# A change to a kernel

A Trainium2 kernel in Tile. Each change is traced through the code before it is run; then its result is given, and at the end why.

## The inputs

From the reference program:

~~~python
D_MODEL = 1024
BATCH = 1
SEQ = 512
DEPTH = 1
GRID_W = 64
CTX_LEN = 256
F_GROUP_W = 128
F_WIDTH = D_MODEL // 2
F_GROUPS = F_WIDTH // F_GROUP_W
D_INNER = (3 * D_MODEL) // 2
SSD_HEAD_DIM = 64
SSD_HEADS = D_INNER // SSD_HEAD_DIM
SSD_GROUPS = 4
D_STATE = 128
CONV_W = 3
CHUNK = 128
CONV_CH = D_INNER + 2 * SSD_GROUPS * D_STATE
N_BRANCH = 2
P_IN = F_WIDTH + D_INNER + CONV_CH + 2 * SSD_HEADS + N_BRANCH * D_MODEL
N_EXPERTS = 16
EC_FACTOR = 2
EXPERT_FF = D_MODEL
N_MOD = 6
RMS_EPS = 1e-6
kernel_name = "hybrid_fnet_ssd_ec_moe_dit_block"
_drawn_inputs = setup_inputs
def setup_inputs(seed: int = 0) -> dict:
    key = jax.random.key(seed)
    ks = jax.random.split(key, 32)
    nrm = lambda k, shape, s: jax.random.normal(k, shape, jnp.float32) * s
    L = DEPTH
    dt0 = jnp.exp(jax.random.uniform(ks[12], (L, 2, SSD_HEADS), jnp.float32, np.log(1e-3), np.log(1e-1)))
    return {
        'x': nrm(ks[0], (BATCH, SEQ, D_MODEL), 1.0),
        'c': nrm(ks[1], (BATCH, D_MODEL), 1.0),
        'ctx': nrm(ks[2], (BATCH, CTX_LEN, D_MODEL), 1.0),
        'c_ctx': nrm(ks[3], (D_MODEL,), 1.0),
        'w_mod': nrm(ks[4], (L, D_MODEL, N_MOD * D_MODEL), 0.5 * D_MODEL ** -0.5),
        'b_mod': nrm(ks[5], (L, N_MOD * D_MODEL), 0.02),
        'norm_mix_pre': 1.0 + nrm(ks[6], (L, D_MODEL), 0.05),
        'norm_mix_post': 1.0 + nrm(ks[7], (L, D_MODEL), 0.05),
        'norm_ffn_pre': 1.0 + nrm(ks[8], (L, D_MODEL), 0.05),
        'norm_ffn_post': 1.0 + nrm(ks[9], (L, D_MODEL), 0.05),
        'w_in': nrm(ks[10], (L, D_MODEL, P_IN), D_MODEL ** -0.5),
        'conv_w': nrm(ks[11], (L, CONV_W, CONV_CH), CONV_W ** -0.5),
        'conv_b': nrm(ks[13], (L, CONV_CH), 0.02),
        'dt_bias': dt0 + jnp.log(-jnp.expm1(-dt0)),
        'a_log': jnp.log(jax.random.uniform(ks[14], (L, 2, SSD_HEADS), jnp.float32, 1.0, 16.0)),
        'd_skip': 1.0 + nrm(ks[15], (L, SSD_HEADS), 0.1),
        'ssd_norm': 1.0 + nrm(ks[16], (L, D_INNER), 0.05),
        'w_fourier': nrm(ks[17], (L, F_WIDTH, D_MODEL), F_WIDTH ** -0.5),
        'w_ssd_out': nrm(ks[18], (L, D_INNER, D_MODEL), D_INNER ** -0.5),
        'b_gate': nrm(ks[19], (L, N_BRANCH, D_MODEL), 0.1),
        'w_out': nrm(ks[20], (L, D_MODEL, D_MODEL), D_MODEL ** -0.5),
        'w_router': nrm(ks[21], (L, D_MODEL, N_EXPERTS), D_MODEL ** -0.5),
        'w_e_gate': nrm(ks[22], (L, N_EXPERTS, D_MODEL, EXPERT_FF), D_MODEL ** -0.5),
        'w_e_up': nrm(ks[23], (L, N_EXPERTS, D_MODEL, EXPERT_FF), D_MODEL ** -0.5),
        'w_e_down': nrm(ks[24], (L, N_EXPERTS, EXPERT_FF, D_MODEL), EXPERT_FF ** -0.5),
    }
def setup_inputs(seed=0):
    import zlib
    import numpy as np
    out = dict(_drawn_inputs(seed))
    spreads = {}
    factors = {'c_ctx': 2.756, 'norm_ffn_post': 3.822}
    for name, (base, spread) in spreads.items():
        noise = np.random.default_rng([zlib.crc32(name.encode()), seed]).standard_normal(out[name].shape)
        drawn = base * np.exp(spread * noise) if base else spread * noise
        out[name] = __import__('jax').numpy.asarray(drawn.astype(out[name].dtype))
    for name, factor in factors.items():
        out[name] = (out[name] * factor).astype(out[name].dtype)
    return out
~~~

## The kernel

This version passes the check below. Parts that the changes do not touch are left out, as marked.

~~~python
from contextlib import ExitStack
import numpy as np
import concourse.bass as bass
import concourse.tile as tile
from concourse import mybir
from concourse._compat import with_exitstack
F32 = mybir.dt.float32
F32R = mybir.dt.float32r
BF16 = mybir.dt.bfloat16
I32 = mybir.dt.int32
AF = mybir.ActivationFunctionType
ALU = mybir.AluOpType
AX = mybir.AxisListType
P = 128
T = 512
TC = 256
D = 1024
KT = 8
G = 4
HG = 6
NH = 24
NCH = 4
NE = 16
CAP = 64
EPS = 1e-6
NEG = -1e30
_COLS = {}
def _col_layout():
    off = 0
    for name, n in (("gain1", 8), ("bsh1", 8), ("bsc1", 8), ("bmod2", 32), ("post1", 8), ("pre2", 8),
                    ("post2", 8), ("cw0", 20), ("cw1", 20), ("cw2", 20), ("cb", 20), ("ssdn", 12),
                    ("bgate", 16), ("dskip", 12), ("cc", 16)):
        _COLS[name] = (off, n)
        off += n
    return off
_NCOL = _col_layout()
WARM = 36
CUTS = ((0, 1024, 2048), (0, 1024, 2048), (0, 1024, 2048), (0, 512, 1024, 1536, 2048))
WARM0 = (24, 4, 8)
PAT = ["sfsfsfsfsfsfsfss"] * 4
ND = 4 * 258 + 2 * P + 257
def _ap(ap, offset, dims):
    return bass.AP(tensor=ap.tensor, offset=ap.offset + offset, ap=dims)
@with_exitstack
def block_kernel(ctx: ExitStack, tc: tile.TileContext, a: dict, out: bass.AP):
    nc = tc.nc
    sync, act, dve, pool, pe = nc.sync, nc.scalar, nc.vector, nc.gpsimd, nc.tensor
    engines = {e.engine for e in (act, dve, pool, pe)}
    cp = ctx.enter_context(tc.tile_pool(name="const", bufs=1))
    sp = ctx.enter_context(tc.tile_pool(name="slab", bufs=1))
    tp = ctx.enter_context(tc.tile_pool(name="tmp", bufs=2))
    dp = ctx.enter_context(tc.tile_pool(name="dscr", bufs=1, space=bass.MemoryType.DRAM))
    pm = ctx.enter_context(tc.tile_pool(name="pmm", bufs=5, space=bass.MemoryType.PSUM))
    ps = ctx.enter_context(tc.tile_pool(name="psd", bufs=3, space=bass.MemoryType.PSUM))
    def S(name, slot):
        return sp.tile([P, 2048], F32, name=name, tag=f"S{slot}")
    def MM(name):
        return pm.tile([P, 512], F32, name=name, tag="mm")
    def SD(name):
        return ps.tile([P, 512], F32, name=name, tag="sd")
    def R(ap):
        return ap.bitcast(F32R)
    def v(t, off, *dims):
        n = int(np.prod(dims))
        s = t[:, off:off + n]
        if len(dims) == 2:
            return s.rearrange("p (a b) -> p a b", b=dims[1])
        if len(dims) == 3:
            return s.rearrange("p (a b c) -> p a b c", b=dims[1], c=dims[2])
        return s
    def in_order(first, engines=engines):
        ins = nc.cur_bb.bb.instructions
        k = next(k for k in reversed(range(len(ins))) if ins[k] is first)
        last = {}
        for i in ins[k:]:
            if i.engine in engines:
                if i.engine in last:
                    tc.add_manual_dep(i, last[i.engine].name,
                                      mybir.DependencyInfo(mybir.DependencyClass.NoSync, mybir.DependencyReason.DATA),
                                      reason="order")
                last[i.engine] = i
    def hold(begin, anchors):
        for i in nc.cur_bb.bb.instructions[begin:]:
            for a in anchors:
                if i.engine == a.engine:
                    tc.add_manual_dep(i, a.name, mybir.DependencyInfo(mybir.DependencyClass.NoSync, mybir.DependencyReason.DATA),
                                      reason="order")
    cols = cp.tile([P, _NCOL], F32, name="cols")
    def col(name, i=0, n=1):
        o, m = _COLS[name]
        return cols[:, o + i:o + i + n]
    xT = [S(f"xT{i}", i) for i in range(2)]
    for i in range(4):
        sync.dma_start(xT[i // 2][:, 1024 * (i % 2):1024 * (i % 2) + 1024], a["xT"][i // 2][:, 1024 * (i % 2):1024 * (i % 2) + 1024])
        if i == 0:
            sync.dma_start(cols, a["cols"])
    misc = S("misc", 20)
    rowc = misc[:, 1952:2048]
    wmod = []
    wav = []
    def load_wave(j):
        w = S(f"wmod{j}", 5 + j % 3)
        sync.dma_start(w, a["wmod1"][j])
        wmod.append(w)
        w = S(f"wav{j}", 21 + j % 2)[:, 0:640]
        sync.dma_start(w, a["w_wave"][j])
        wav.append(w)
    load_wave(0)
    cT = S("cT", 3)
    sync.dma_start(cT, a["ctxT"])
    sync.dma_start(rowc, a["rowc"])
    mats = cp.tile([P, 2 * P + 64], F32, name="mats")
    ones, ident = mats[:, 0:P], mats[:, P:2 * P]
    iota = mats[:, 2 * P:2 * P + 64]
    dts_ = S("dts", 19)
    U, L, SLs, SUs = [dts_[:, 1536 + P * i:1536 + P * i + P] for i in range(4)]
    pool.memset(ones, 1.0)
    for m, sgn, base, op in ((ident, 1, 0, ALU.is_equal), (U, 1, 0, ALU.is_ge), (L, -1, 0, ALU.is_ge),
                             (SLs, -1, -1, ALU.is_ge), (SUs, 1, -1, ALU.is_ge)):
        pool.affine_select(out=m, in_=ones, pattern=[[sgn, P]], compare_op=op, fill=0.0, base=base,
                           channel_multiplier=-sgn)
    pool.iota(iota, pattern=[[1, 64]], base=0, channel_multiplier=0, allow_small_or_imprecise_dtypes=True)
    Ub = cp.tile([P, P], BF16, name="Ub")
    onesb = cp.tile([P, P], BF16, name="onesb")
    zerob = cp.tile([P, P], BF16, name="zerob")
    pool.memset(zerob, 0.0)
    pool.tensor_copy(Ub, U)
    pool.tensor_copy(onesb, ones)
    sel = cp.tile([P, 2], F32, name="sel")
    dve.tensor_add(sel, ident[:, 0:2], ident[:, 32:34])
    dve.tensor_add(sel, sel, ident[:, 64:66])
    dve.tensor_add(sel, sel, ident[:, 96:98])
    act.activation(misc[:, 1280:1281], ones[:, 0:1], AF.Silu)
    cc = v(misc, 1024, 8, 32)
    pool.memset(cc, 0.0)
    act.activation(cc[:, :, 0:2], col("cc", 0, 16).rearrange("p (k e) -> p k e", e=2), AF.Silu)
    rs = S("rs", 18)
    rtok = cp.tile([P, 4, 6], F32, name="rtok")
    pss = MM("pss")
    prs = MM("prs")
    wc_ps = [SD(f"w0c_{i}") for i in range(2)]
    def rstd_tok(y, ssum, m, t, n):
        dve.tensor_scalar(m, ssum, 1.0 / n, EPS, op0=ALU.mult, op1=ALU.add)
        newton(y, m, t)
    def newton(y, m, t, between=()):
        fill = iter(between)
        def step(f, *args, **kw):
            f(*args, **kw)
            next(fill, lambda: None)()
        def myy():
            if y.shape[-1] == 1:
                step(dve.scalar_tensor_tensor, t, y, m, y, op0=ALU.mult, op1=ALU.mult)
            else:
                step(dve.tensor_mul, t, y, m)
                step(dve.tensor_mul, t, t, y)
        step(dve.tensor_scalar, y.bitcast(I32), m.bitcast(I32), -0.5, float(0x5F1FFFF9), op0=ALU.mult, op1=ALU.add)
        myy()
        step(dve.tensor_scalar, t, t, -0.703952253, 0.703952253 * 2.38924456, op0=ALU.mult, op1=ALU.add)
        step(dve.tensor_mul, y, y, t)
        myy()
        step(dve.tensor_scalar, m, t, 0.375, -1.25, op0=ALU.mult, op1=ALU.add)
        step(dve.tensor_mul, t, t, m)
        dve.scalar_tensor_tensor(y, t, 1.875, y, op0=ALU.add, op1=ALU.mult)
        for f in fill:
            f()
    def bcast_rows(dst, src, n):
        for c in range(n):
            pe.matmul(dst[:, 128 * c:128 * c + 128], lhsT=src[:, c:c + 1].to_broadcast([P, P]), rhs=ident,
                      start=True, stop=True)
    zero = rs[:, 1536:1792].bitcast(BF16)
    pool.memset(rs[:, 1536:1792], 0.0)
    def sum_squares(pss, src, slots, w):
        q = [S(f"sq{w}{i}", slots[i]) for i in range(len(src))]
        sq = [t[:, 1024 * k:1024 * k + 1024] for t in q for k in range(2)]
        n = len(sq) - 1
        for i, p in enumerate(sq):
            act.activation(p, src[i // 2][:, 1024 * (i % 2):1024 * (i % 2) + 1024], AF.Square)
            for h in range(512, w - 1, -256) if w == 256 else (512,):
                dve.tensor_add(p[:, 0:h], p[:, 0:h], p[:, h:2 * h])
            if 0 < i < n:
                dve.tensor_add(sq[0][:, 0:w], sq[0][:, 0:w], p[:, 0:w])
        for c in range(w // 128):
            for k in (0, n):
                pe.matmul(pss[:, c:c + 1], lhsT=sq[k][:, 128 * c:128 * c + 128], rhs=ones[:, 0:1], start=(k == 0), stop=(k == n))
    bsc1p = dts_[:, 1392:1400]
    dve.tensor_scalar_add(bsc1p, col("bsc1", 0, 8), 1.0)
    gps = SD("gps")
    modc = v(dts_, 1400, 8, 4)
    def gemv(j, between=()):
# ... lines 190 to 197 left out
        gsb = tp.tile([P, 256], F32, name=f"gsb{j}", tag="xw")
        act.copy(gsb, gps[:, 0:256])
        for s in range(2):
            pe.matmul(gps[:, 256 + 4 * j + 2 * s:258 + 4 * j + 2 * s], lhsT=gsb[:, 128 * s:128 * s + 128], rhs=sel,
                      start=True, stop=True)
        dve.tensor_scalar_add(modc[:, j, 0:2], gps[:, 256 + 4 * j:258 + 4 * j], col("bsh1", j))
        dve.tensor_scalar(modc[:, j, 2:4], gps[:, 258 + 4 * j:260 + 4 * j], bsc1p[:, j:j + 1], col("gain1", j),
                          op0=ALU.add, op1=ALU.mult)
    rsb = rs[:, 0:768]
    wl_ps = [MM(f"w0_{i}") for i in range(5)]
    def warm(dst, n):
        for _ in range(n):
            pe.matmul(dst, lhsT=zerob, rhs=zerob[:, None, :].to_broadcast([P, 4, P]), start=True, stop=True)
    def split(hi, lo, src):
        act.copy(hi, src)
        dve.tensor_sub(lo, src, hi.bitcast(F32))
    wavs = {}
    def wave_weights(j):
        wavs[j] = S(f"wavs{j}", (8, 9, 17)[j % 3])
        split(R(wavs[j][:, 0:640]), R(wavs[j][:, 640:1280]), wav[j])
    warm(wl_ps[4], 1)
    first = nc.cur_bb.bb.instructions[-1]
    warm(wl_ps[4], WARM0[0])
    sum_squares(pss, xT, (2, 4), 512)
    rstd_tok(rtok[:, 0, 0:4], pss[:, 0:4], rtok[:, 1, 0:4], rtok[:, 2, 0:4], D)
    wave_weights(0)
    gemv(0, (lambda: warm(wl_ps[4], WARM0[1]), lambda: bcast_rows(prs, rtok[:, 0, 0:4], 4),
             lambda: act.copy(rsb[:, 0:512], prs)))
    warm(wl_ps[4], WARM0[2])
    hhi = [S(f"hhi{i}", 10 + i) for i in range(2)]
    hlo = [S(f"hlo{i}", 12 + i) for i in range(2)]
    chi, clo = S("chi", 14), S("clo", 15)
    def HH(kt):
        return R(v(hhi[kt // 4], 512 * (kt % 4), 512))
    def HL(kt):
        return R(v(hlo[kt // 4], 512 * (kt % 4), 512))
    def CH(kt):
        return R(v(chi, 256 * kt, 256))
    def CL(kt):
        return R(v(clo, 256 * kt, 256))
    def make_h(j):
        xs = v(xT[j // 4], 512 * (j % 4), 512)
        dve.tensor_mul(xs, xs, rsb[:, 0:512])
        dve.tensor_scalar(xs, xs, modc[:, j, 2:3], modc[:, j, 0:1], op0=ALU.mult, op1=ALU.add)
        act.copy(HH(j), xs)
        dve.tensor_sub(HL(j), xs, HH(j).bitcast(F32))
    def make_c(j):
# ... lines 245 to 257 left out
        dve.tensor_sub(CL(j), cs, CH(j).bitcast(F32))
    def mm3(dst, wh, wl, kt, hi, lo, nk=KT, start=True, stop=True):
        pe.matmul(dst, lhsT=wh, rhs=hi, start=(kt == 0 and start), stop=False)
        pe.matmul(dst, lhsT=wh, rhs=lo, start=False, stop=False)
        pe.matmul(dst, lhsT=wl, rhs=hi, start=False, stop=(kt == nk - 1 and stop))
    def conv(psum, ct, dst, rows, width):
        with tc.high_priority():
            act.activation(dst, psum, AF.Identity, bias=col("cb", ct), scale=col("cw1", ct))
            d3 = dst.rearrange("p (r w) -> p r w", w=width)
            p3 = psum.rearrange("p (r w) -> p r w", w=width)
            dve.scalar_tensor_tensor(d3[:, :, 1:width], p3[:, :, 0:width - 1], col("cw0", ct), d3[:, :, 1:width],
                                     op0=ALU.mult, op1=ALU.add)
            dve.scalar_tensor_tensor(d3[:, :, 0:width - 1], p3[:, :, 1:width], col("cw2", ct), d3[:, :, 0:width - 1],
                                     op0=ALU.mult, op1=ALU.add)
            act.activation(dst, dst, AF.Silu)
    CT_OF = lambda g, i: g * 3 + i if i < 3 else (12 + g if i == 3 else 16 + g)
    raw = []
    def wtile(idx, slot=None):
        if not raw:
            raw.append(S("raw", 7))
        w = raw[0][:, 1024 * (idx % 2):1024 * (idx % 2) + 1024]
        sync.dma_start(w, a["w_rest"][idx])
        hl = S(f"whl{idx}", (9, 18)[idx % 2] if slot is None else slot)
        with tc.high_priority():
            split(R(hl[:, 0:1024]), R(hl[:, 1024:2048]), w)
        return R(hl[:, 0:1024]), R(hl[:, 1024:2048])
    def proj_tile(idx, lat, ctxp=None):
        whi, wlo = wtile(idx)
        for kt in range(KT):
            wh = whi[:, 128 * kt:128 * kt + 128]
            wl = wlo[:, 128 * kt:128 * kt + 128]
            mm3(lat, wh, wl, kt, HH(kt), HL(kt))
            if ctxp is not None:
                mm3(ctxp, wh, wl, kt, CH(kt), CL(kt))
    A = [S("A0", 16)]
    wc = [wc_ps[i // 2][:, 256 * (i % 2):256 * (i % 2) + 256] for i in range(4)]
    def wave_ctx(j):
        make_c(j)
        for i in range(4):
            wh, wl = R(wavs[j][:, 128 * i:128 + 128 * i]), R(wavs[j][:, 640 + 128 * i:768 + 128 * i])
            mm3(wc[i], wh, wl, j, CH(j), CL(j), start=False, stop=(i % 2 == 1))
# ... lines 299 to 318 left out
    B = [S("B0", 17)]
    def conv_group(g, i, lat, ctxp):
        dst = A[g][:, 512 * i:512 * i + 512] if i < 4 else B[g][:, 0:512]
        conv(lat, CT_OF(g, i), dst, 8, 64)
        for k in range(len(ctxp)):
            j = i + 1 - len(ctxp) + k
            conv(ctxp[k], CT_OF(g, j), B[g][:, 512 + 256 * j:768 + 256 * j], 1, 256)
# ... lines 326 to 335 left out
    for p, hi, lo, n in ((pdt, HH, HL, 512), (pdc, CH, CL, 256)):
        for kt in range(KT):
# ... lines 338 to 340 left out
    with tc.high_priority():
# ... lines 342 to 362 left out
        NT = 6
# ... lines 364 to 379 left out
        for k, (m, lo) in enumerate(((U, 0), (L, 24), (SLs, 0), (SUs, 24))):
# ... lines 381 to 390 left out
        pk = v(pt, 192, 2, 48)
# ... lines 392 to 405 left out
        rowd = dp.tile([2, 96, 128], F32, name="rowd")
        sync.dma_start(rowd.rearrange("d c t -> c d t"), rowsb.rearrange("c (d t) -> c d t", d=2))
    def run(work):
        for _ in work:
            pass
    def ssd(g):
        X = A[g]
# ... lines 413 to 425 left out
        H = lambda d, c: Hs[d][:, 384 * c:384 * c + 384]
        def weighted(w, c, name):
            t = tp.tile([P, 384], F32, name=name, tag="xw")
            dve.tensor_tensor(t.rearrange("p (h q) -> p h q", h=HG),
                              tok(c)[:, 0:384].rearrange("p (h q) -> p h q", h=HG),
                              w[:, :, None].to_broadcast([P, HG, 64]), op=ALU.mult)
            return t
# ... lines 433 to 453 left out
        cb = tp.tile([P, 512], F32, name=f"cb{g}", tag="cb")
# ... lines 455 to 479 left out
        def products(c, parts):
            py = SD(f"py{g}{c}")
            for b, (mk, rb) in enumerate(parts):
                for hb in range(3):
                    h = 3 * b + hb
                    i, j = divmod(h, 2)
                    for k, (l, r) in enumerate(((tok(c), mk), (H(0, c), rb[:, 0]), (H(1, c), rb[:, 1]))):
                        pe.matmul(py[64 * j:64 * j + 64, 128 * i:128 * i + 128], lhsT=l[:, 64 * h:64 * h + 64], rhs=r[:, hb],
                                  start=(k == 0), stop=(k == 2))
            yv = X[:, 0:1536].rearrange("p (i t) -> p i t", i=3)[:, :, 128 * c:128 * c + 128]
            dve.tensor_add(yv, yv, v(py, 0, 3, 128))
# ... lines 491 to 500 left out
    def zgate(g, base):
        for i in range(3):
            p = MM(f"z{g}{i}")
            proj_tile(base + i, p)
            sz = tp.tile([P, 512], F32, name=f"sz{g}{i}", tag="sz")
# ... lines 506 to 508 left out
            sq = tp.tile([P, 512], F32, name=f"sq{g}{i}", tag="sz")
# ... lines 510 to 531 left out
    mod2 = cp.tile([P, 32], F32, name="mod2")
    def mod_cols(ps_):
        for p in ps_:
            w = S(f"wm2_{p}", 21 + p % 2)
            sync.dma_start(w, a["wmod2"][p])
            for s in range(2):
                wv = w[:, 1024 * s:1024 * s + 1024]
                dve.scalar_tensor_tensor(wv, wv, 1.0, crow, op0=ALU.mult, op1=ALU.mult,
                                         accum_out=mod2[:, 2 * p + s:2 * p + s + 1])
    uT = S("uT", 14)
    u3 = v(uT, 0, 4, 512)
    def fourier_in():
        for i in range(4):
            p = MM(f"uf{i}")
            proj_tile(24 + i, p)
            act.copy(u3[:, i], p)
            yield
    def weave(pattern, main, fill):
        for ch in pattern:
            next(main if ch == "s" else fill, None)
        run(main)
        run(fill)
    fills = {}
    def chained(*works):
        for w in works:
            yield from w
# ... lines 558 to 583 left out
    v256 = tp.tile([1, 512], F32, name="v256", tag="sz")
    act.copy(v256, p[0:1, :])
    fh, fl = S("fh", 14), S("fl", 15)
    for g in range(4):
# ... lines 588 to 595 left out
        ta = tp.tile([P, 257], F32, name=f"ta{g}", tag="xw")
        act.copy(ta, pa[:, 0:257])
        ft = tp.tile([P, 512], F32, name=f"ft{g}", tag="cb")
# ... lines 599 to 603 left out
    def gate(idx, j, ba, dst):
        p = MM(f"gt{idx}")
        proj_tile(idx, p)
        act.activation(dst, p, AF.Sigmoid, bias=col("bgate", 8 * ba + j))
# ... lines 608 to 617 left out
    rsty = tp.tile([P, 512], F32, name="rsty", tag="cb")
# ... lines 619 to 627 left out
    SH2, G2 = mod2[:, 8:16], mod2[:, 16:24]
    pmr = SD("pmr")
    pe.transpose(pmr[0:32, 0:128], mod2, ident)
    mrow = tp.tile([32, 128], F32, name="mrow", tag="sz")
    act.copy(mrow, pmr[0:32, 0:128])
    modd = dp.tile([32, 128], F32, name="modd")
# ... lines 634 to 639 left out
    sel16 = cp.tile([P, NE], F32, name="sel16")
# ... lines 641 to 644 left out
    for kt in range(KT):
        pe.matmul(plb[:, 0:NE], lhsT=SH2[:, kt:kt + 1].to_broadcast([P, P]), rhs=wr[:, kt, 0:NE], start=(kt == 0), stop=(kt == KT - 1))
    lb = cp.tile([P, NE], F32, name="lb")
# ... lines 648 to 653 left out
        for kt in range(4):
# ... lines 655 to 662 left out
        act.activation(yv(yh, k), y, AF.Copy, scale=col("ssdn", k))
        dve.scalar_tensor_tensor(yv(yl, k), y, col("ssdn", k), yv(yh, k).bitcast(F32), op0=ALU.mult, op1=ALU.subtract)
    mh, ml = [S("mh0", 16), None], [S("ml0", 0), None]
    h2 = [None, None]
    tv = lambda t, c: t[c // 2][:, 1024 * (c % 2):1024 * (c % 2) + 1024]
    mix0 = [MM(f"mix0{c}") for c in range(NCH)]
    wo0, wo1 = {}, {}
    def mix_step(dst, w, c, kt):
        l, l2 = R(mv(mh, kt)[:, 128 * c:128 * c + 128]), R(mv(ml, kt)[:, 128 * c:128 * c + 128])
        rh, rl = [t[:, 512 * (kt % 2):512 * (kt % 2) + 512] for t in w[kt // 2]]
        pe.matmul(dst, lhsT=l, rhs=rh, start=(kt == 0), stop=False)
        pe.matmul(dst, lhsT=l, rhs=rl, start=False, stop=False)
        pe.matmul(dst, lhsT=l2, rhs=rh, start=False, stop=(kt == KT - 1))
    nxt = [51]
    def next_unit(slot=None):
        nxt[0] += 1
        return wtile(nxt[0] - 1, slot)
# ... lines 680 to 685 left out
        for kt in range(12):
# ... lines 687 to 702 left out
    for kt in (6, 7):
# ... lines 704 to 708 left out
    h2 = [S("h20", 17), S("h21", 19)]
    st = cp.tile([P, 4, 2], F32, name="st")
    affs = cp.tile([P, 2, 2, 32], F32, name="affs")
# ... lines 712 to 714 left out
    ssq = cp.tile([P, 5, 2, 2], F32, name="ssq")
    rsd = cp.tile([P, 5, 2], F32, name="rsd")
    rtmp = cp.tile([P, 2, 2], F32, name="rtmp")
    work, mix1 = {}, {}
    def half(c, n, p):
        junk = tp.tile([P, 512], F32, name=f"jm{c}{n}", tag="sz")
        act.activation(junk, p, AF.Square, scale=D ** -0.5, accum_out=ssq[:, c, 0, n:n + 1])
        h = tv(h2, c)[:, 512 * n:512 * n + 512]
        if n == 0:
            dve.tensor_mul(h, p, G1[:, 0:512])
        else:
            act.copy(h, p)
            pool.tensor_mul(h, h, G1[:, 512:1024])
    def rsqrt(step, lo, hi, between=()):
        y, m, t = rsd[:, step, lo:hi], rtmp[:, 0, lo:hi], rtmp[:, 1, lo:hi]
        dve.scalar_tensor_tensor(m, ssq[:, step, lo:hi, 0], EPS, ssq[:, step, lo:hi, 1], op0=ALU.add, op1=ALU.add)
        newton(y, m, t, between)
    def residual(c):
        x, h = tv(hx, c), tv(h2, c)
        if not work:
            wk = S("wk", 7)
            work.update({i: wk[:, 1024 * (i % 2):1024 * (i % 2) + 1024] for i in range(NCH)})
        for n in range(2):
            sl = slice(512 * n, 512 * n + 512)
            dve.scalar_tensor_tensor(x[:, sl], h[:, sl], rsd[:, c, 0:1], x[:, sl], op0=ALU.mult, op1=ALU.add)
            junk = tp.tile([P, 512], F32, name=f"jx{c}{n}", tag="sz")
            act.activation(junk, x[:, sl], AF.Square, scale=D ** -0.5, accum_out=ssq[:, c + 1, 1, n:n + 1])
    def transposed(c):
        for n in range(2):
            p = SD(f"hTp{c}{n}")
            for k in range(4):
                o = 512 * n + 128 * k
                pe.transpose(p[:, 128 * k:128 * k + 128], tv(hx, c)[:, o:o + 128], ident)
            o = work[c][:, 512 * n:512 * n + 512]
            if n == 0 and c == NCH - 1:
                dve.tensor_copy(o, p)
            else:
                act.copy(o, p)
    lg = {}
    def logits(c):
        lg[c] = MM(f"lg{c}")
        for n in range(2):
            for g in range(4):
                kt = 4 * n + g
                pe.matmul(lg[c][32 * g:32 * g + 32, 0:128], lhsT=wr[:, kt], rhs=work[c][:, 128 * kt:128 * kt + 128],
                          start=(n == 0), stop=(n == 1))
    def summed(c):
        lp = tp.tile([P, 128], F32, name=f"lp{c}", tag="sz")
        act.copy(lp, lg[c][:, 0:128])
        pe.matmul(lg[c][:, 128:128 + NE], lhsT=lp, rhs=sel16, start=True, stop=True)
    def softmax(c):
        def negmax_exp():
            dve.tensor_reduce(st[:, c, 0:1], aff[c], axis=AX.X, op=ALU.max, negate=True)
            act.activation(aff[c], aff[c], AF.Exp, bias=st[:, c, 0:1], accum_out=st[:, c, 1:2])
        return (lambda: dve.scalar_tensor_tensor(aff[c], lg[c][:, 128:128 + NE], rsd[:, c + 1, 1:2], lb, op0=ALU.mult,
                                                 op1=ALU.add),
                negmax_exp,
                lambda: dve.reciprocal(st[:, c, 1:2], st[:, c, 1:2]),
                lambda: dve.tensor_scalar_mul(aff[c], aff[c], st[:, c, 1:2]))
    def by_expert(c):
        k = c % 2
        pe.transpose(lg[c][0:48, 256:384], affs[:, k].rearrange("p h e -> p (h e)")[:, 0:48], ident)
        act.copy(tk[:, 128 * k:128 * k + 128], lg[c][0:48, 256:384])
    def second_norm(c):
        act.activation(tv(h2, c), tv(hx, c), AF.Copy, scale=rsd[:, c + 1, 1:2])
    def second_half(c, lo=0, hi=KT):
        if lo == 0:
            mix1[c] = MM(f"mix1{c}")
        for kt in range(lo, hi):
            mix_step(mix1[c], wo1, c, kt)
    tk = tp.tile([48, 256], F32, name="tk", tag="cb")
    best = tp.tile([48, 65], F32, name="best", tag="xw")
    pool.memset(best[:, 0:1], 2.0)
    for c in range(NCH):
        half(c, 0, mix0[c])
    first = tc.nc.cur_bb.bb.instructions[-1]
    second_half(0)
    half(0, 1, mix1[0])
# ... lines 793 to 815 left out
    transposed(2)
    wp = MM("wp")
    warm(wp, 3)
    summed(1)
# ... lines 820 to 828 left out
    f1[1]()
    nop = lambda: None
    rsqrt(4, 1, 2, (nop, f2[0], f2[1], f1[2], f1[3]))
    logits(3)
# ... lines 833 to 851 left out
    b2 = tp.tile([NE, 2, 65], F32, name="b2", tag="sz")
    dve.tensor_copy(b2[:, 0], best[32:48])
    dve.tensor_tensor(b2[:, 1], best[0:NE], b2[:, 0, 64::-1], op=ALU.min)
    thr = cp.tile([NE, 1], F32, name="thr")
    dve.tensor_reduce(thr, b2[:, 1], axis=AX.X, op=ALU.max)
    dg = cp.tile([NE, NE], F32, name="dg")
    dve.tensor_scalar_mul(dg, ident[0:NE, 0:NE], thr)
    pv = SD("pv")
    pe.matmul(pv[:, 0:NE], lhsT=ones[0:NE, :], rhs=dg, start=True, stop=True)
    first = nc.cur_bb.bb.instructions[-1]
    ge = cp.tile([P, 4, 2, NE], BF16, name="ge")
    gv = ge.rearrange("p (h k) s e -> p h k s e", k=2)
    vb = pv[:, None, None, 0:NE].to_broadcast([P, 2, 2, NE])
    dve.tensor_tensor(gv[:, :, :, 0], affv, vb, op=ALU.is_gt)
    dve.tensor_tensor(gv[:, :, :, 1], affv, vb, op=ALU.is_equal)
    ppos = SD("ppos")
    pe.matmul(ppos[:, 0:128], lhsT=zerob, rhs=zerob, start=True, stop=False)
    for c in range(NCH):
        for k in range(c + 1):
            pe.matmul(ppos[:, 32 * c:32 * c + 32], lhsT=Ub if k == c else onesb, rhs=ge[:, k].rearrange("p a e -> p (a e)"),
                      start=False, stop=False)
    for k in range(NCH):
        pe.matmul(v(ppos, 0, 4, 2, NE)[:, :, 1], lhsT=onesb, rhs=ge[:, k, 0][:, None, :].to_broadcast([P, 4, NE]),
                  start=False, stop=(k == NCH - 1))
    warm(wp, 6)
    in_order(first, {pe.engine})
    slot = cp.tile([P, 4, NE], F32, name="slot")
    sl2 = tp.tile([P, 4, 2, NE], F32, name="sl2", tag="sz")
    dve.tensor_tensor(sl2, v(ppos, 0, 4, 2, NE), ge, op=ALU.mult)
    dve.scalar_tensor_tensor(slot, sl2[:, :, 0], -1.0, sl2[:, :, 1], op0=ALU.add, op1=ALU.add)
    acc = None
    wnames = ("w_eg", "w_eu", "w_ed")
    FIRST = (21, 22, 23, 8, 10, 11, 12, 13, 14, 16, 0, 3, 9, 4, 6, 5, 1, 2, 20, 21, 22, 8, 23)
    RING = (10, 11, 12, 13, 14, 16, 0, 3, 4, 1, 2, 20, 21, 22, 23)
    ring = [0]
    def ring_tile(name):
        i = ring[0]
        ring[0] += 1
        return S(name, FIRST[i] if i < len(FIRST) else RING[(i - len(FIRST)) % len(RING)])
    def weights(kind, q):
        tiles = {}
        for k in range(4):
            if kind == "w_eu" and q == NE // 2 - 1 and k == 2:
                G3.append(ring_tile("g3")[:, 0:1024])
                for n in range(2):
                    p = SD(f"g3{n}")
                    bcast_rows(p, mod2[:, 24 + 4 * n:28 + 4 * n], 4)
                    act.copy(G3[0][:, 512 * n:512 * n + 512], p)
            for e in range(2):
                tiles[k, e] = ring_tile(f"{kind}{q}{k}{e}")
            cuts = CUTS[k] if kind == "w_ed" and q == NE // 2 - 1 else (0, 2048)
            for lo, hi in zip(cuts, cuts[1:]):
                for e in range(2):
                    sync.dma_start(tiles[k, e][:, lo:hi], a[kind][2 * q + e, k][:, lo:hi])
        return tiles
    G3 = []
    def expert_mm(w, lhs, pout, ks=(0, 1, 2, 3)):
        for k in ks:
            for i in range(2):
                kt = 2 * k + i
                for n in range(2):
                    for e in range(2):
                        pe.matmul(pout[n][64 * e:64 * e + 64, :], lhsT=lhs(kt)[:, 64 * e:64 * e + 64],
                                  rhs=w[k, e][:, 1024 * i + 512 * n:1024 * i + 512 * n + 512],
                                  start=(kt == 0), stop=(kt == KT - 1))
    fst = cp.tile([P, 7, 4], F32, name="fst")
    def scatter(q, m, pd, pT, afs):
        yeh = tp.tile([P, 256], F32, name=f"yeh{q}{m}", tag="sz")
        yel = tp.tile([P, 256], F32, name=f"yel{q}{m}", tag="xw")
        act.activation(R(yeh), pd, AF.Copy, scale=afs)
        dve.scalar_tensor_tensor(R(yel), pd, afs, yeh, op0=ALU.mult, op1=ALU.subtract)
        for i in range(2):
            p = SD(f"sc{q}{m}{i}")
            pv = v(p, 0, 2, 256)
            for c in range(2):
                for k, y in enumerate((yeh, yel)):
                    pe.matmul(pv[:, c], lhsT=R(pT[:, 2 * i + c]), rhs=R(y), start=(k == 0), stop=(k == 1))
            av = v(acc[i], 0, 2, 1024)[:, :, 256 * m:256 * m + 256]
            if q == 0:
                dve.tensor_copy(av, pv)
            else:
                dve.tensor_add(av, av, pv)
            if q == NE // 2 - 1:
                for c in range(2):
                    junk = tp.tile([P, 256], F32, name=f"jk{m}{i}{c}", tag="sz")
                    sq = fst[:, m, 2 * i + c:2 * i + c + 1]
                    if m == 3 and i == 1:
                        dve.scalar_tensor_tensor(junk, av[:, c], 1.0 / D, av[:, c], op0=ALU.mult, op1=ALU.mult, accum_out=sq)
                    else:
                        act.activation(junk, av[:, c], AF.Square, scale=D ** -0.5, accum_out=sq)
                pool.tensor_tensor(av, av, G3[0][:, None, 256 * m:256 * m + 256].to_broadcast([P, 2, 256]), op=ALU.mult)
    for q in range(NE // 2):
        pk_ = S(f"pk{q}", 7 + q % 2)
        xe = v(pk_, 0, 8, 128)
        pm_ = v(pk_, 1024, 4, 128)
        pT = tp.tile([P, 4, 128], F32, name=f"pTs{q}", tag="cb")
        dve.tensor_tensor(pm_.rearrange("p c (e s) -> p c e s", e=2), iota[:, None, None, :].to_broadcast([P, 4, 2, 64]),
                          slot[:, :, 2 * q:2 * q + 2][:, :, :, None].to_broadcast([P, 4, 2, 64]), op=ALU.is_equal)
        wg = weights("w_eg", q)
        pg = [MM(f"pg{q}{n}") for n in range(2)]
        for k in range(4):
            for kt in (2 * k, 2 * k + 1):
                p = SD(f"xe{q}{kt}")
                for c in range(NCH):
                    pe.matmul(p[:, 0:128], lhsT=tv(h2, c)[:, 128 * kt:128 * kt + 128], rhs=pm_[:, c], start=(c == 0),
                              stop=(c == NCH - 1))
                act.activation(xe[:, kt], p[:, 0:128], AF.Identity, bias=SH2[:, kt:kt + 1], scale=G2[:, kt:kt + 1])
            expert_mm(wg, lambda kt: xe[:, kt], pg, (k,))
        p = SD(f"pT{q}")
        for c in range(NCH):
            pe.transpose(p[:, 128 * c:128 * c + 128], pm_[:, c], ident)
        act.copy(R(pT), v(p, 0, 4, 128))
        p = SD(f"as{q}")
        for c in range(NCH):
            pe.matmul(p[:, 0:NE], lhsT=pm_[:, c], rhs=aff[c], start=(c == 0), stop=(c == NCH - 1))
        afs = tp.tile([P, 1], F32, name=f"afs{q}", tag="afs")
        for e in range(2):
            act.copy(afs[64 * e:64 * e + 64], p[64 * e:64 * e + 64, 2 * q + e:2 * q + e + 1])
        wu = weights("w_eu", q)
        pu = [MM(f"pu{q}{n}") for n in range(2)]
        expert_mm(wu, lambda kt: xe[:, kt], pu)
        hh = S(f"hid{q}", 9)
        hid, hidT = hh[:, 0:1024], v(hh, 1024, 8, 128)
        for n in range(2):
            hv = hid[:, 512 * n:512 * n + 512]
            act.activation(hv, pg[n], AF.Silu)
            dve.tensor_mul(hv, hv, pu[n])
            p = SD(f"ht{q}{n}")
            for k in range(4):
                pe.transpose(p[:, 128 * k:128 * k + 128], hv[:, 128 * k:128 * k + 128], ident)
            act.copy(hidT[:, 4 * n:4 * n + 4], v(p, 0, 4, 128))
        wd = weights("w_ed", q)
        pd = []
        if q == 0:
            acc = [S("acc0", 6), S("acc1", 5)]
        for n in range(2):
            for m in (2 * n, 2 * n + 1):
                o = 256 * (m % 2)
                if m % 2 == 0 or q == NE // 2 - 1:
                    pd.append(MM(f"pd{q}{m}"))
                for kt in range(KT):
                    for e in range(2):
                        pe.matmul(pd[-1][64 * e:64 * e + 64, o:o + 256], lhsT=hidT[:, kt, 64 * e:64 * e + 64],
                                  rhs=wd[m, e][:, 256 * kt:256 * kt + 256], start=(kt == 0), stop=(kt == KT - 1))
                scatter(q, m, pd[-1][:, o:o + 256], pT, afs)
    for m in (1, 2):
        dve.tensor_add(fst[:, 0], fst[:, 0], fst[:, m])
    dve.scalar_tensor_tensor(fst[:, 4], fst[:, 3], EPS, fst[:, 0], op0=ALU.add, op1=ALU.add)
    newton(fst[:, 5], fst[:, 4], fst[:, 6])
    for c, cuts in ((0, (0, 512, 1024)), (1, (0, 1024)), (3, (0, 512, 1024)), (2, (0, 1024))):
        for lo, hi in zip(cuts, cuts[1:]):
            x, y, r = tv(hx, c)[:, lo:hi], tv(acc, c)[:, lo:hi], fst[:, 5, c:c + 1]
            if c == 3:
                act.activation(y, y, AF.Copy, scale=r)
                pool.tensor_add(x, x, y)
            else:
                dve.scalar_tensor_tensor(x, y, r, x, op0=ALU.mult, op1=ALU.add)
            sync.dma_start(out[128 * c:128 * c + 128, lo:hi], x)
def _dft():
    r = np.arange(P)
    p = np.arange(256).reshape(2, P).T
    k = np.arange(257)
    ang = 2 * np.pi / 512 * ((p[:, :, None] * k) % 512)
    m = 2 * np.pi / P * ((r[:, None] * r[None, :]) % P)
    pad = lambda t: np.pad(t, ((0, 0), (0, 0), (0, 1))).reshape(P, -1)
    alt = np.zeros((P, 257))
    alt[0] = 1.0 - 2.0 * (k % 2)
    dft = np.concatenate([pad(np.cos(ang)), pad(np.sin(ang)), np.cos(m) / 256, np.sin(m) / 256, alt], 1)
    return dft.astype(np.float32)
def _layout(x, c, ctx, c_ctx, w_mod, b_mod, norm_mix_pre, norm_mix_post, norm_ffn_pre, norm_ffn_post,
            w_in, conv_w, conv_b, dt_bias, a_log, d_skip, ssd_norm, w_fourier, w_ssd_out, b_gate, w_out,
            w_router, w_e_gate, w_e_up, w_e_down):
    n = lambda t: np.asarray(t, dtype=np.float32)
    pk = lambda t: n(t).reshape(-1, P).T
    A = {}
    bm = n(b_mod)[0].reshape(6, D)
    parts = {"gain1": pk(norm_mix_pre), "bsh1": pk(bm[0]), "bsc1": pk(bm[1]), "bmod2": pk(bm[2:]),
             "post1": pk(norm_mix_post), "pre2": pk(norm_ffn_pre), "post2": pk(norm_ffn_post),
             "cw0": pk(n(conv_w)[0, 0]), "cw1": pk(n(conv_w)[0, 1]), "cw2": pk(n(conv_w)[0, 2]), "cb": pk(conv_b),
             "ssdn": pk(ssd_norm), "bgate": pk(b_gate), "dskip": pk(np.repeat(n(d_skip)[0], 64)),
             "cc": np.stack([pk(c), pk(c_ctx)], 2).reshape(P, 16)}
    A["cols"] = np.concatenate([parts[k] for k in _COLS], 1)
    A["dft"] = _dft()
    A["xT"] = n(x)[0].T.reshape(2, 4, P, T).transpose(0, 2, 1, 3).reshape(2, P, 2048)
    A["ctxT"] = n(ctx)[0].T.reshape(KT, P, TC).transpose(1, 0, 2).reshape(P, 2048)
    A["rowc"] = np.concatenate([np.broadcast_to(n(t)[0].reshape(1, 48), (P, 48)) for t in (dt_bias, a_log)], 1)
    wm = n(w_mod)[0].reshape(KT, P, 6, 8, P)
    A["wmod1"] = wm[:, :, 0:2].transpose(3, 1, 0, 2, 4).reshape(8, P, 2048)
    wi = n(w_in)[0]
    ct = lambda off, i: wi[:, off + P * i:off + P * i + P]
    xs, bt, cm, z, uf, gt = (lambda i: ct(2048, i)), (lambda i: ct(3584, i)), (lambda i: ct(4096, i)), \
        (lambda i: ct(512, i)), (lambda i: ct(0, i)), (lambda i: ct(4656, i))
    w0 = np.concatenate([xs(0), xs(1), xs(2), bt(0), cm(0)], 1)
    A["w_wave"] = w0.reshape(KT, P, 640)
    A["w_dt"] = wi[:, 4608:4656].reshape(KT, P, 48).transpose(1, 0, 2).reshape(P, 384)
    tiles = []
    for g in range(1, G):
        tiles += [xs(3 * g + i) for i in range(3)] + [bt(g), cm(g)] + [z(3 * g - 3 + i) for i in range(3)]
    tiles += [uf(i) for i in range(4)] + [z(9 + i) for i in range(3)] + [gt(8 + i) for i in range(8)] + [gt(i) for i in range(8)]
    units = [np.stack(tiles).reshape(47, KT, P, P).transpose(0, 2, 1, 3).reshape(47, P, D)]
    for w in (w_fourier, w_ssd_out):
        w = n(w)[0].reshape(-1, P, 8, P).transpose(2, 0, 1, 3).reshape(-1, 8, P, P)
        units.append(w.transpose(0, 2, 1, 3).reshape(-1, P, D))
    wo = n(w_out)[0].reshape(4, 2, P, 2, 512).transpose(3, 0, 2, 1, 4).reshape(2, 4, P, D)
    units[-1] = np.insert(units[-1], (3, 6, 9, 12), wo[0], axis=0)
    units.append(wo[1])
    A["w_rest"] = np.concatenate(units)
    A["crow"] = n(c).reshape(1, D)
    wt = n(w_mod)[0][:, 2 * D:].T.reshape(16, 2, P, D)
    A["wmod2"] = wt.transpose(0, 2, 1, 3).reshape(16, P, 2048)
    A["xtok"] = n(x)[0].reshape(2, 2, P, D).transpose(0, 2, 1, 3).reshape(2, P, 2048)
    A["w_rout"] = n(w_router)[0].reshape(KT, P, NE).transpose(1, 0, 2).reshape(P, 128)
    for k, w in (("w_eg", w_e_gate), ("w_eu", w_e_up), ("w_ed", w_e_down)):
        t = n(w)[0].reshape(NE, KT, P, 4, 256)
        t = t.transpose((0, 2, 3, 1, 4) if k == "w_ed" else (0, 2, 1, 3, 4))
        A[k] = t.reshape(NE, P, 4, 2048).transpose(0, 2, 1, 3)
    return {k: np.ascontiguousarray(t, dtype=np.float32) for k, t in A.items()}
def kernel(**inputs):
# ... lines 1070 to 1074 left out
    for name, a in _layout(**inputs).items():
        arrays[f"in_{name}_dram"] = a
        args[name] = nc.dram_tensor(f"in_{name}_dram", a.shape, mybir.dt.from_np(a.dtype), kind="ExternalInput").ap()
    out = nc.dram_tensor("out_0_dram", (T, D), F32, kind="ExternalOutput").ap()
# ... lines 1079 to 1083 left out
~~~

## The check

Each version is built for the chip and then run in the instruction-level simulator with its race detector on. The run must end, and the outputs must be finite and agree with the reference within bounds. A version can fail by a data race, a semaphore race, a deadlock, NaN or inf, wrong values, a read of memory that it has not written, or a refusal by the build. The simulator fills memory that was never written with NaN and refuses most reads of bytes that still belong to an earlier tile. Tile gives a tile its slot at its first write; tiles of one tag take their slots in the order in which the code first writes them, while other ready work may be reordered; a deadlock over slots is found when the kernel is built.

## Change 1, to the kernel above

~~~diff
--- before.py
+++ after.py
@@ -74,6 +74,15 @@
         last = {}
         for i in ins[k:]:
             if i.engine in engines:
+                if i.engine in last:
+                    tc.add_manual_dep(i, last[i.engine].name,
+                                      mybir.DependencyInfo(mybir.DependencyClass.NoSync, mybir.DependencyReason.DATA),
+                                      reason="order")
+                last[i.engine] = i
+    def hold_order(begin, engines_):
+        last = {}
+        for i in nc.cur_bb.bb.instructions[begin:]:
+            if i.engine in engines_:
                 if i.engine in last:
                     tc.add_manual_dep(i, last[i.engine].name,
                                       mybir.DependencyInfo(mybir.DependencyClass.NoSync, mybir.DependencyReason.DATA),
@@ -879,10 +888,10 @@
     sl2 = tp.tile([P, 4, 2, NE], F32, name="sl2", tag="sz")
     dve.tensor_tensor(sl2, v(ppos, 0, 4, 2, NE), ge, op=ALU.mult)
     dve.scalar_tensor_tensor(slot, sl2[:, :, 0], -1.0, sl2[:, :, 1], op0=ALU.add, op1=ALU.add)
-    acc = None
-    wnames = ("w_eg", "w_eu", "w_ed")
-    FIRST = (21, 22, 23, 8, 10, 11, 12, 13, 14, 16, 0, 3, 9, 4, 6, 5, 1, 2, 20, 21, 22, 8, 23)
-    RING = (10, 11, 12, 13, 14, 16, 0, 3, 4, 1, 2, 20, 21, 22, 23)
+    NP = NE // 2
+    acc = []
+    FIRST = (21, 22, 23, 8, 10, 11, 12, 13, 14, 16, 0, 3, 9, 4, 6, 5, 1, 2, 20, 21, 22, 23, 10, 11)
+    RING = (12, 13, 14, 16, 0, 3, 9, 4, 1, 2, 20, 21, 22, 23, 10, 11)
     ring = [0]
     def ring_tile(name):
         i = ring[0]
@@ -891,109 +900,138 @@
     def weights(kind, q):
         tiles = {}
         for k in range(4):
-            if kind == "w_eu" and q == NE // 2 - 1 and k == 2:
-                G3.append(ring_tile("g3")[:, 0:1024])
-                for n in range(2):
-                    p = SD(f"g3{n}")
-                    bcast_rows(p, mod2[:, 24 + 4 * n:28 + 4 * n], 4)
-                    act.copy(G3[0][:, 512 * n:512 * n + 512], p)
             for e in range(2):
                 tiles[k, e] = ring_tile(f"{kind}{q}{k}{e}")
-            cuts = CUTS[k] if kind == "w_ed" and q == NE // 2 - 1 else (0, 2048)
+            cuts = CUTS[k] if kind == "w_ed" and q == NP - 1 else (0, 2048)
             for lo, hi in zip(cuts, cuts[1:]):
                 for e in range(2):
                     sync.dma_start(tiles[k, e][:, lo:hi], a[kind][2 * q + e, k][:, lo:hi])
         return tiles
-    G3 = []
-    def expert_mm(w, lhs, pout, ks=(0, 1, 2, 3)):
-        for k in ks:
-            for i in range(2):
-                kt = 2 * k + i
-                for n in range(2):
-                    for e in range(2):
-                        pe.matmul(pout[n][64 * e:64 * e + 64, :], lhsT=lhs(kt)[:, 64 * e:64 * e + 64],
-                                  rhs=w[k, e][:, 1024 * i + 512 * n:1024 * i + 512 * n + 512],
-                                  start=(kt == 0), stop=(kt == KT - 1))
+    def expert_mm(w, xe, pout):
+        for kt in range(KT):
+            for n in range(2):
+                for e in range(2):
+                    o = 1024 * (kt % 2) + 512 * n
+                    pe.matmul(pout[n][64 * e:64 * e + 64, :], lhsT=xe[:, kt, 64 * e:64 * e + 64],
+                              rhs=w[kt // 2, e][:, o:o + 512], start=(kt == 0), stop=(kt == KT - 1))
     fst = cp.tile([P, 7, 4], F32, name="fst")
-    def scatter(q, m, pd, pT, afs):
-        yeh = tp.tile([P, 256], F32, name=f"yeh{q}{m}", tag="sz")
-        yel = tp.tile([P, 256], F32, name=f"yel{q}{m}", tag="xw")
-        act.activation(R(yeh), pd, AF.Copy, scale=afs)
-        dve.scalar_tensor_tensor(R(yel), pd, afs, yeh, op0=ALU.mult, op1=ALU.subtract)
-        for i in range(2):
-            p = SD(f"sc{q}{m}{i}")
-            pv = v(p, 0, 2, 256)
-            for c in range(2):
-                for k, y in enumerate((yeh, yel)):
-                    pe.matmul(pv[:, c], lhsT=R(pT[:, 2 * i + c]), rhs=R(y), start=(k == 0), stop=(k == 1))
-            av = v(acc[i], 0, 2, 1024)[:, :, 256 * m:256 * m + 256]
-            if q == 0:
-                dve.tensor_copy(av, pv)
-            else:
-                dve.tensor_add(av, av, pv)
-            if q == NE // 2 - 1:
-                for c in range(2):
-                    junk = tp.tile([P, 256], F32, name=f"jk{m}{i}{c}", tag="sz")
-                    sq = fst[:, m, 2 * i + c:2 * i + c + 1]
-                    if m == 3 and i == 1:
-                        dve.scalar_tensor_tensor(junk, av[:, c], 1.0 / D, av[:, c], op0=ALU.mult, op1=ALU.mult, accum_out=sq)
-                    else:
-                        act.activation(junk, av[:, c], AF.Square, scale=D ** -0.5, accum_out=sq)
-                pool.tensor_tensor(av, av, G3[0][:, None, 256 * m:256 * m + 256].to_broadcast([P, 2, 256]), op=ALU.mult)
-    for q in range(NE // 2):
-        pk_ = S(f"pk{q}", 7 + q % 2)
-        xe = v(pk_, 0, 8, 128)
-        pm_ = v(pk_, 1024, 4, 128)
-        pT = tp.tile([P, 4, 128], F32, name=f"pTs{q}", tag="cb")
+    def gather(q):
+        pk_ = S(f"pk{q}", 7)
+        xe, pm_ = v(pk_, 0, 8, 128), v(pk_, 1024, 4, 128)
         dve.tensor_tensor(pm_.rearrange("p c (e s) -> p c e s", e=2), iota[:, None, None, :].to_broadcast([P, 4, 2, 64]),
                           slot[:, :, 2 * q:2 * q + 2][:, :, :, None].to_broadcast([P, 4, 2, 64]), op=ALU.is_equal)
+        picked[q] = (xe, pm_)
+        for kt in range(KT):
+            if kt % 4 == 0:
+                p = v(SD(f"xe{q}{kt}"), 0, 4, 128)
+            for c in range(NCH):
+                pe.matmul(p[:, kt % 4], lhsT=tv(h2, c)[:, 128 * kt:128 * kt + 128], rhs=pm_[:, c], start=(c == 0),
+                          stop=(c == NCH - 1))
+            if kt % 4 == 3:
+                for k in range(kt - 3, kt + 1):
+                    act.activation(xe[:, k], p[:, k % 4], AF.Identity, bias=SH2[:, k:k + 1], scale=G2[:, k:k + 1])
+            yield
+    def scatter(q, ys, pT):
+        for n in range(2):
+            for c in range(NCH):
+                p = SD(f"sc{q}{n}{c}")
+                for k in range(2):
+                    o = 1024 * k + 512 * n
+                    pe.matmul(p, lhsT=R(pT[c // 2][:, 128 * (c % 2):128 * (c % 2) + 128]), rhs=R(ys[:, o:o + 512]),
+                              start=(k == 0), stop=(k == 1))
+                av = tv(acc, c)[:, 512 * n:512 * n + 512]
+                if q == 0:
+                    dve.tensor_copy(av, p)
+                else:
+                    dve.tensor_add(av, av, p)
+                yield
+    def scatter_last(m, ys, pT):
+        for i in range(2):
+            p = v(SD(f"sl{m}{i}"), 0, 2, 256)
+            for c in range(2):
+                for k in range(2):
+                    o = 1024 * k + 256 * m
+                    pe.matmul(p[:, c], lhsT=R(pT[i][:, 128 * c:128 * c + 128]), rhs=R(ys[:, o:o + 256]), start=(k == 0),
+                              stop=(k == 1))
+            av = v(acc[i], 0, 2, 1024)[:, :, 256 * m:256 * m + 256]
+            dve.tensor_add(av, av, p)
+            for c in range(2):
+                junk = tp.tile([P, 256], F32, name=f"jk{m}{i}{c}", tag="sz")
+                sq = fst[:, m, 2 * i + c:2 * i + c + 1]
+                if m == 3 and i == 1:
+                    dve.scalar_tensor_tensor(junk, av[:, c], 1.0 / D, av[:, c], op0=ALU.mult, op1=ALU.mult, accum_out=sq)
+                else:
+                    act.activation(junk, av[:, c], AF.Square, scale=D ** -0.5, accum_out=sq)
+            pool.tensor_tensor(av, av, G3[:, None, 256 * m:256 * m + 256].to_broadcast([P, 2, 256]), op=ALU.mult)
+    def scaled(ys, lo, hi, pd, afs):
+        yh_, yl_ = ys[:, lo:hi], ys[:, 1024 + lo:1024 + hi]
+        act.activation(R(yh_), pd, AF.Copy, scale=afs)
+        dve.scalar_tensor_tensor(R(yl_), pd, afs, yh_, op0=ALU.mult, op1=ALU.subtract)
+    picked = {}
+    begin_experts = len(nc.cur_bb.bb.instructions)
+    run(gather(0))
+    for q in range(NP):
+        last = q == NP - 1
+        xe, pm_ = picked.pop(q)
         wg = weights("w_eg", q)
         pg = [MM(f"pg{q}{n}") for n in range(2)]
-        for k in range(4):
-            for kt in (2 * k, 2 * k + 1):
-                p = SD(f"xe{q}{kt}")
-                for c in range(NCH):
-                    pe.matmul(p[:, 0:128], lhsT=tv(h2, c)[:, 128 * kt:128 * kt + 128], rhs=pm_[:, c], start=(c == 0),
-                              stop=(c == NCH - 1))
-                act.activation(xe[:, kt], p[:, 0:128], AF.Identity, bias=SH2[:, kt:kt + 1], scale=G2[:, kt:kt + 1])
-            expert_mm(wg, lambda kt: xe[:, kt], pg, (k,))
-        p = SD(f"pT{q}")
-        for c in range(NCH):
-            pe.transpose(p[:, 128 * c:128 * c + 128], pm_[:, c], ident)
-        act.copy(R(pT), v(p, 0, 4, 128))
+        expert_mm(wg, xe, pg)
+        hid = [tp.tile([P, 512], F32, name=f"hid{q}{n}", tag="sz") for n in range(2)]
+        for n in range(2):
+            act.activation(hid[n], pg[n], AF.Silu)
+        wu = weights("w_eu", q)
+        if last:
+            G3 = ring_tile("g3")[:, 0:1024]
+            for n in range(2):
+                p = SD(f"g3{n}")
+                bcast_rows(p, mod2[:, 24 + 4 * n:28 + 4 * n], 4)
+                act.copy(G3[:, 512 * n:512 * n + 512], p)
+        pu = [MM(f"pu{q}{n}") for n in range(2)]
+        expert_mm(wu, xe, pu)
+        for n in range(2):
+            dve.tensor_mul(hid[n], hid[n], pu[n])
         p = SD(f"as{q}")
         for c in range(NCH):
             pe.matmul(p[:, 0:NE], lhsT=pm_[:, c], rhs=aff[c], start=(c == 0), stop=(c == NCH - 1))
         afs = tp.tile([P, 1], F32, name=f"afs{q}", tag="afs")
         for e in range(2):
             act.copy(afs[64 * e:64 * e + 64], p[64 * e:64 * e + 64, 2 * q + e:2 * q + e + 1])
-        wu = weights("w_eu", q)
-        pu = [MM(f"pu{q}{n}") for n in range(2)]
-        expert_mm(wu, lambda kt: xe[:, kt], pu)
-        hh = S(f"hid{q}", 9)
-        hid, hidT = hh[:, 0:1024], v(hh, 1024, 8, 128)
+        hidT = []
         for n in range(2):
-            hv = hid[:, 512 * n:512 * n + 512]
-            act.activation(hv, pg[n], AF.Silu)
-            dve.tensor_mul(hv, hv, pu[n])
             p = SD(f"ht{q}{n}")
             for k in range(4):
-                pe.transpose(p[:, 128 * k:128 * k + 128], hv[:, 128 * k:128 * k + 128], ident)
-            act.copy(hidT[:, 4 * n:4 * n + 4], v(p, 0, 4, 128))
+                pe.transpose(p[:, 128 * k:128 * k + 128], hid[n][:, 128 * k:128 * k + 128], ident)
+            hidT.append(v(tp.tile([P, 512], F32, name=f"hidT{q}{n}", tag="cb"), 0, 4, 128))
+            act.copy(hidT[n], v(p, 0, 4, 128))
+        p = SD(f"pT{q}")
+        for c in range(NCH):
+            pe.transpose(p[:, 128 * c:128 * c + 128], pm_[:, c], ident)
+        pT = [tp.tile([P, 256], F32, name=f"pTs{q}{i}", tag="xw") for i in range(2)]
+        for i in range(2):
+            act.copy(R(pT[i]), p[:, 256 * i:256 * i + 256])
         wd = weights("w_ed", q)
-        pd = []
         if q == 0:
             acc = [S("acc0", 6), S("acc1", 5)]
-        for n in range(2):
-            for m in (2 * n, 2 * n + 1):
-                o = 256 * (m % 2)
-                if m % 2 == 0 or q == NE // 2 - 1:
-                    pd.append(MM(f"pd{q}{m}"))
-                for kt in range(KT):
-                    for e in range(2):
-                        pe.matmul(pd[-1][64 * e:64 * e + 64, o:o + 256], lhsT=hidT[:, kt, 64 * e:64 * e + 64],
-                                  rhs=wd[m, e][:, 256 * kt:256 * kt + 256], start=(kt == 0), stop=(kt == KT - 1))
-                scatter(q, m, pd[-1][:, o:o + 256], pT, afs)
+        ys = S(f"ys{q}", 8)
+        for m in range(4):
+            o = 256 * (m % 2)
+            if m % 2 == 0 or last:
+                pd = MM(f"pd{q}{m}")
+            for kt in range(KT):
+                for e in range(2):
+                    pe.matmul(pd[64 * e:64 * e + 64, o:o + 256], lhsT=hidT[kt // 4][:, kt % 4, 64 * e:64 * e + 64],
+                              rhs=wd[m, e][:, 256 * kt:256 * kt + 256], start=(kt == 0), stop=(kt == KT - 1))
+            if last:
+                scaled(ys, 256 * m, 256 * m + 256, pd[:, o:o + 256], afs)
+                if m > 0:
+                    scatter_last(m - 1, ys, pT)
+            elif m % 2 == 1:
+                scaled(ys, 256 * m - 256, 256 * m + 256, pd, afs)
+        if last:
+            scatter_last(3, ys, pT)
+        else:
+            weave("fsfsfsfsfsfsfsfs", scatter(q, ys, pT), gather(q + 1))
+    hold_order(begin_experts, {pe.engine})
     for m in (1, 2):
         dve.tensor_add(fst[:, 0], fst[:, 0], fst[:, m])
     dve.scalar_tensor_tensor(fst[:, 4], fst[:, 3], EPS, fst[:, 0], op0=ALU.add, op1=ALU.add)
~~~

### Trace

**1. The diff, hunk by hunk.**
- `hold_order(begin, engines_)` is new. It chains same-engine instructions from an index, with the body that `in_order` has.
- `acc = []`, `NP = 8`; `wnames` is dropped. `FIRST` now has 24 entries, `RING` has 16, and slot 8 leaves the ring.
- `weights` loses its g3 branch, and `expert_mm` takes `xe` whole.
- `gather`, `scatter` and `scatter_last` are new bodies, the first two being generators. They touch slots S7 and S8, tag `sd`, and `acc`.
- In the loop, `hid` moves to tag `sz`, `hidT` to `cb`, `pT` (two tiles) to `xw`, and `ys` to S8. A `weave` interleaves scatter(q) with gather(q+1).
- `hold_order(begin_experts, {pe.engine})` is called after the loop.

**2. Does the PE chain close a cycle?** It adds an edge from each PE instruction to the previous one in code order, starting at `run(gather(0))`. Such edges agree with code order. First writes within a tag also follow code order. A cycle would therefore need a place where, in code order, a tile's first write comes before the last access of the slot's earlier holder. The next steps look for one, pool by pool.

**3. The weight ring.** q=0 uses `FIRST` exactly.
- w_eg0 takes 21,22,23,8,10,11,12,13.
- w_eu0 takes 14,16,0,3,9,4,6,5.
- w_ed0 takes 1,2,20,21,22,23,10,11.

Slots 21,22,23,10,11 are reused from w_eg0, whose last reader, `expert_mm(wg, xe, pg)`, comes earlier.

For q=1, w_eg1 takes 12,13 (w_eg0) and 14,16,0,3,9,4 (w_eu0). w_eu1 takes 1,2,20,21,22,23,10,11 (w_ed0), and w_ed1 takes 12..4 (w_eg1). Every old holder is read out before the new `weights` call.

A middle pair, q=4, starts at ring offset 72 mod 16 = 8. w_eg4 takes 1..11, w_eu4 takes 12..4, and w_ed4 takes 1..11 again, after w_eg4's matmuls.

At q=7 the offset is 144 mod 16 = 0. w_eg7 takes 12..4, w_eu7 takes 1..11, g3 takes 12, and w_ed7 takes 13,14,16,0,3,9,4,1. g3 follows w_eg7's matmuls. The last w_ed7 tile follows `expert_mm(wu, xe, pu)`, which reads slot 1. The shift of one harms nothing.

**4. Fixed slots.** `acc = [S("acc0", 6), S("acc1", 5)]` replaces w_eu0 tiles 6 and 7. Its first write is in scatter(0), after the pu matmuls. Neither 5 nor 6 is in `RING`. `ys0` in slot 8 follows w_eg0's tile (1,1), already consumed.

Later, `ys{q+1}` is written after all sc matmuls of scatter(q), because the weave drains both generators before the next trip. Slots 17 and 19 (`h2`) are in neither list. `hx`'s slots lie in lines left out; the old lists already covered every slot number in the new ones, so no new slot is claimed.

**5. Is slot 7 overwritten too early?** gather(q+1) writes `pm_` of pk{q+1} with one buffer, where the old code alternated 7 and 8. After gather(q) itself, the users of pk{q} are `expert_mm(wg…)`, `expert_mm(wu…)`, the `as{q}` matmuls and the `pT{q}` transposes. All stand before `weave(` in the code. `picked.pop(q)` took the APs earlier and nothing after the weave uses them. pk0 replaces `wk`, whose `logits` readers come earlier, and that slot was pk0's before too.

**6. The temporary tags, two buffers each.**
- `sz`: hid{q}0 and hid{q}1 live from Silu to the `ht` transposes. The only other loop users are the `jk` tiles, emitted after those transposes. sl2 and b2 were read before.
- `cb`: hidT 0 and 1 live through the pd matmuls, with no third tile in the loop.
- `xw`: pTs{q}0 and 1 live through scatter, and the next pair comes a trip later. `best` is consumed before.
- Sizes: `sz` and `cb` already hold 512 floats, and `xw` holds 384 in `weighted`. No tag grows.

**7. PSUM slots.** Tag `mm` has five buffers. Live in code order are pg (2) until Silu, pu (2) until `tensor_mul`, then pd. At q=7 four pd tiles come one after another, each emptied by `scaled`; old pg and pu are dead by then.

Tag `sd` has three. In the weave one xe tile stays open over four f steps while sc tiles come between. With xe{q+1}0, sc00 and sc01 holding three, sc02 needs sc00 back, and sc00's DVE copy or add depends on nothing later. At the fourth f step four activations free the xe tile. No tile waits on its own successor.

**8. Accumulation groups.** In `gather` four groups share a bank, `p[:, kt % 4]`, each finishing all four c before the next starts. By the Trainium skill's PSUM page, a `first_mm` clears written-bits over the bank and quadrants but leaves the data. Finished columns therefore survive.

In `pd`, m=0 ends at kt=7 before m=1 starts at o=256. The interleaved e groups use partitions 0–63 and 64–127, which are different quadrants. `scatter_last` runs its two c groups one after the other. No open group is cleared.

**9. Indices and values.** For m=1, `scaled(ys, 0, 512, pd, afs)`; for m=3, (512, 1024). The low part sits 1024 higher. scatter reads `o = 1024 * k + 512 * n`, which fits. At q=7 each m writes 256 columns, and `scatter_last(m - 1…)` reads a range already written; m=3 is called after the loop.

pT[i] holds columns 256i of the transposes, so c maps to `pT[c // 2][:, 128 * (c % 2)…]`, correct. hidT[kt // 4][:, kt % 4] matches the ht blocks of 512. The weight columns match the old ones: 1024*(kt%2)+512n in `w[kt // 2, e]`.

Is `acc` initialised everywhere? At q=0 `tensor_copy` covers n=0,1 by c=0..3, all 4096 columns.

**10. Names in closures.** `acc`, `G3` and `picked` are read when called. scatter runs after `acc` is bound, and scatter_last only at q=7 after `G3 = ring_tile("g3")`. `last` is local in both helper functions. The weave pattern has eight f and eight s, matching the yields, and `run` drains the tails.

**11. Operand rules.** The matmuls read `R(pT…)` and `R(ys…)`. Their writers, `act.copy(R(pT[i]), …)`, `act.activation(R(yh_), …)` and the DVE op into `R(yl_)`, all write as float32r. Each DVE op has at most one PSUM tensor: `tensor_mul(hid, hid, pu)`, `tensor_add(av, av, p)`. GpSimd touches only SBUF (`av`, `G3`). An sc output is 512 fp32, one bank.

**12. Unordered accesses?** Both ScalarE and VectorE read pd, but through tiles, so waits are generated. On the last pass the squares read `av` before `pool.tensor_tensor(av, av, …)` writes it, and the tracked write-after-read orders that. The NoSync chain replaces no wait.

**13. Weighing.** No fault was found. The riskiest access is gather(q+1)'s write of `pm_` into the single slot 7; it closes because `weave(` stands after the `as` and `pT` readers. Left over is unseen code holding a `cb`, `xw` or `sz` tile past the loop, of which the printed final lines show none. The forecast is that the version passes.

Verdict before the run: it passes the check (chance of passing: 86 in 100).

### Result

The version passed the check. It also gave the right result on a Trainium2 chip.

## Why change 1 passed

A near version deadlocked:

~~~text
DeadlockException: Deadlock detected!
Tile w_ed731_7550 (needed by I-7552, InstDMACopy from kernel.py::908) is waiting for a slot of tag 'S1' of pool 'slab' (bufs=1); all of that tag's slots are held by g3_7431.
If the tiles on a line above must be live at the same time, raise bufs= for their tag or give some of them another tag.
  line 1117, in kernel: with _tile.TileContext(nc) as tc:
~~~

From that version to this one:

~~~diff
--- before.py
+++ after.py
@@ -977,4 +977,8 @@
         pg = [MM(f"pg{q}{n}") for n in range(2)]
         expert_mm(wg, xe, pg)
+        hid = [tp.tile([P, 512], F32, name=f"hid{q}{n}", tag="sz") for n in range(2)]
+        for n in range(2):
+            act.activation(hid[n], pg[n], AF.Silu)
+        wu = weights("w_eu", q)
         if last:
             G3 = ring_tile("g3")[:, 0:1024]
@@ -983,8 +987,4 @@
                 bcast_rows(p, mod2[:, 24 + 4 * n:28 + 4 * n], 4)
                 act.copy(G3[:, 512 * n:512 * n + 512], p)
-        hid = [tp.tile([P, 512], F32, name=f"hid{q}{n}", tag="sz") for n in range(2)]
-        for n in range(2):
-            act.activation(hid[n], pg[n], AF.Silu)
-        wu = weights("w_eu", q)
         pu = [MM(f"pu{q}{n}") for n in range(2)]
         expert_mm(wu, xe, pu)
~~~

The place that could most easily have broken is the ring position of `G3 = ring_tile("g3")[:, 0:1024]`. G3 is read until the end: `scatter_last(3, ys, pT)` ends in a `pool.tensor_tensor` on G3. That call needs the pd of m=3, whose matmuls read `wd[3, 1]`. So no w_ed7 tile may take G3's slot.

`RING` has 16 entries. w_eg7 starts at entry 0 and takes 12,13,14,16,0,3,9,4. In this version `wu = weights("w_eu", q)` comes next and takes 1,2,20,21,22,23,10,11. g3 then wraps to 12, and w_ed7 takes 13,14,16,0,3,9,4,1. Its last tile follows w_eu7's first tile in slot 1, which `expert_mm(wu, xe, pu)` has finished reading. Slot 12 is not taken again.

In the near version g3 came before w_eu, so g3 took slot 1 and w_eu7 took 2,20,21,22,23,10,11,12. w_ed7's eighth tile then wanted slot 1: the message names w_ed731 waiting for `'S1'`, held by g3. That tile could only be released after work that needs w_ed731. The deciding rule, that a tile waits until the one-buffer slot's holder is released, is in the message; the slots and the reading order are in the code.

The trace in hindsight. The forecast was right. Step 3 decided it: its lists for q=7 put g3 in 12 and w_ed7 in 13,14,16,0,3,9,4,1, and both recount correctly.

It checked that g3 and the last w_ed7 tile follow the earlier holders' readers, but never said that G3 must outlive all of w_ed7. Step 13 accordingly ranked slot 7 as riskiest, whereas the near version broke on G3.

Step 1 is false in "slot 8 leaves the ring": the old `RING` holds no 8, and `FIRST` keeps one of its two 8s; `RING` gains 9.

Step 4's placing of `hx` rests on left-out lines. The pass settles that doubt and the leftover one about `cb`, `xw` and `sz`, for this build and this chip run.

To carry over. When a tile drawn from a rotating slot list lives past the draws that follow it, list the slots of those later draws and check that none meets it before its last reader; moving the draw by one group changes the slot.
